# A change to a kernel

A Trainium2 kernel in raw Bass. Each change is traced through the code before it is run; then its result is given, and at the end why.

## The inputs

From the reference program:

~~~python
D_MODEL = 1024
BATCH = 1
SEQ = 512
DEPTH = 1
CHUNK = 64
N_LEFT_CHUNKS = 8
BAND = (N_LEFT_CHUNKS + 1) * CHUNK
ATT_HEADS = 8
ATT_HEAD_DIM = 64
D_ATT = ATT_HEADS * ATT_HEAD_DIM
D_CONV = D_MODEL // 2
CONV_WIDTH = 3
MAX_REL = 128
N_REL = 2 * MAX_REL + 1
EPS = 1e-6
NEG_BIG = -1e30
IN_SIZES = (D_ATT, D_ATT, D_ATT, D_ATT, D_CONV, D_CONV, D_CONV, D_CONV, D_MODEL, D_MODEL)
IN_COLS = sum(IN_SIZES)
IN_SPLITS = tuple(int(s) for s in np.cumsum(IN_SIZES)[:-1])
DEPTH_2 = 2
HEAD_DIM = 128
N_HEADS_A = 4
A_WIDTH = N_HEADS_A * HEAD_DIM
IDX_HEADS = 8
IDX_DIM = 64
IDX_TOPK_MAX = 256
N_HEADS_B = 4
GLA_DK = 64
GLA_DV = 128
GLA_GATE_RANK = 16
GLA_TAU = 16.0
B_WIDTH = N_HEADS_B * GLA_DV
N_HEADS_C = 8
C_WIDTH = N_HEADS_C * HEAD_DIM
SB_QBLOCK = 128
ROPE_THETA = 500000.0
ROPE_FRACTION = 4
D_FF = 4 * D_MODEL
N_EVEN = (DEPTH_2 + 1) // 2
N_ODD = DEPTH_2 // 2
AB_PROJ = sum(AB_SIZES)
_drawn_inputs = setup_inputs
def setup_inputs(seed=0):
    out = dict(first_inputs(seed))
    for name, value in second_inputs(seed + 1).items():
        if name != "x":
            out[name + "_2"] = value
    return out
def setup_inputs(seed=0):
    import zlib
    import numpy as np
    out = dict(_drawn_inputs(seed))
    spreads = {}
    factors = {'rel_bias': 4.642,
     'conv_b': 4.54,
     'gq_a_2': 8.0,
     'gk_a_2': 8.0,
     'b_gate_2': 2.978,
     'g_gla_2': 6.639,
     'gq_c_2': 8.0,
     'gk_c_2': 8.0}
    for name, (base, spread) in spreads.items():
        noise = np.random.default_rng([zlib.crc32(name.encode()), seed]).standard_normal(out[name].shape)
        drawn = base * np.exp(spread * noise) if base else spread * noise
        out[name] = __import__('jax').numpy.asarray(drawn.astype(out[name].dtype))
    for name, factor in factors.items():
        out[name] = (out[name] * factor).astype(out[name].dtype)
    return out
~~~

## The kernel

This version passes the check below. Parts that the changes do not touch are left out, as marked.

~~~python
from contextlib import ExitStack
import numpy as np
import concourse.bass as bass
from concourse import mybir
P = 128
S = 512
D = 1024
KC = D // P
NT = S // P
TW = 256
CH = 64
NCH = S // CH
EPS = 1e-6
# ... lines 14 to 38 left out
OFF = [0, 128, 384, 768]
# ... lines 40 to 51 left out
        self.st = Step(FFN[f], p)
# ... lines 53 to 72 left out
    def tile(self, k):
        return self._at(self.t0 + k, self.nt)
# ... lines 75 to 85 left out
        self.eng, self.sem, self.done, self.k, self.i, self.per = eng, sem, 0, 0, None, 0
# ... lines 87 to 90 left out
        self.done, self.i, self.k = self.done + n * self.per, None, 0
    def step(self, ins):
        ins.then_inc(self.sem, 1)
        if self.i is None:
            self.done += 1
            self.eng.wait_ge(self.sem, self.done)
        else:
            self.k += 1
            self.eng.wait_ge(self.sem, self.i * self.per + (self.done + self.k))
def build(nc, xT, wst, quart_d, par_d, wg_d, rb_d, small_d, mask_d, tab_d, tok_d, gain_d, twice_d, out):
    with ExitStack() as ctx:
# ... lines 102 to 113 left out
        mh, ml, oh, ol = ch, cl, nh, nl
        wide = sb("wide", [P, 16, S])
        tmp = sb("tmp", [P, 8, S])
# ... lines 117 to 125 left out
        ones = sb("ones", [P, P])
# ... lines 127 to 130 left out
        ps = {b: ctx.enter_context(nc.psum_tensor(f"ps_{b}", [P, S], F))
              for b in ("G0", "G1", "C0", "C1", "C2", "AV", "ST", "SX")}
# ... lines 133 to 139 left out
        acc = [fb[:, n, :] for n in range(2)]
# ... lines 141 to 148 left out
        TOK = [tuple(tokn[:, 8 + 20 * n + 4 * j:12 + 20 * n + 4 * j] for j in range(5)) for n in range(2)]
# ... lines 150 to 165 left out
        w_hi, w_lo = sem("w_hi"), sem("w_lo")
        done = {b: sem(f"done_{b}") for b in ps}
# ... lines 168 to 188 left out
        sq_ready, sq_added, sq_used, acc_set = (sem(n) for n in ("sq_ready", "sq_added", "sq_used", "acc_set"))
        masks_set, rt_set = sem("masks_set"), sem("rt_set")
        r_set, carried = sem("r_set"), sem("carried")
        st_x, st_y, st_applied = sem("st_x"), sem("st_y"), sem("st_applied")
# ... lines 193 to 203 left out
        use, count = {}, {}
# ... lines 205 to 221 left out
        MIDWAY = ((), (3, 4), (7, 8), (11, 12), (15, 16), (19, 20, 21))
        AFTER = ((0, 1, 2), (5, 6), (9, 10), (13, 14), (17, 18), (22, 23))
# ... lines 224 to 227 left out
        for b, key in Z:
# ... lines 229 to 275 left out
        for prev, g in ((None, 0), (8, 1), (10, None)):
            book_group(prev, g)
        for prev in (12, 14, 16, 18):
# ... lines 279 to 286 left out
        def ready(eng, key):
            b, n = use[key]
            passed(eng, done[b], n + 1)
        def release(ins, key):
            ins.then_inc(moved[use[key][0]], 1)
# ... lines 292 to 295 left out
        STAT, SQ = {}, {}
        nst = nsq = 0
        for key in ([("norm", 0), ("norm", 2), ("norm", 1)] + [("gla", p, j) for p in range(2) for j in range(2)]
                    + [("norm", 3), ("norm", 4)]
                    + [("qk", n) for n in range(8, 24)] + [("norm", 5)]):
# ... lines 301 to 304 left out
        ADD_OF = {0: 0, 2: 8, 3: 24, 4: 32, 5: 40}
# ... lines 306 to 337 left out
        def _(sp):
# ... lines 339 to 356 left out
            sp.wait_ge(w_lo, 1)
            load_half(0)
            load_half(1)
            sp.wait_ge(w_lo, 2)
# ... lines 361 to 367 left out
            def pair(i):
                for s in range(2):
                    sp.wait_ge(w_lo, i * 2 + (s - 1))
# ... lines 371 to 387 left out
            def load_tile(t):
                sp.wait_ge(w_lo, t - 1)
# ... lines 390 to 392 left out
            def part_loads(pt):
# ... lines 394 to 396 left out
                sp.wait_ge(w_lo, t0 + 3)
                load_quarter(pt, B11, flat(raw[pt.st.slot(0)]))
                sp.wait_ge(w_lo, t0 + 4)
# ... lines 400 to 448 left out
        def _(pe):
            mm = nc.tensor.matmul
            booked = {}
            def take(key):
                b, n = use[key]
                assert booked.get(b, 0) == n, (key, booked.get(b, 0), n)
                booked[b] = n + 1
                passed(pe, moved[b], n)
# ... lines 457 to 461 left out
            def need_tile(st, k):
                pe.wait_ge(w_lo, st.tile(k) + 1)
# ... lines 464 to 467 left out
            def project(st, k, tile, col, xh, xl, chunks=range(KC), xoff=0, each=None, end=False):
# ... lines 469 to 471 left out
                for c in chunks:
                    if each is not None:
# ... lines 474 to 477 left out
            def project_some(st, k, xh, xl, chunks, first, last):
                o = take_block(st, k) if first else ps[f"G{st.bank(k)}"]
                s, col = st.slot(k // 2), k % 2 * P
                for c in chunks:
                    ins = three(o[:], wh[s][:, c, col:col + P], wl[s][:, c, col:col + P], xh[:, c, :], xl[:, c, :],
                                first and c == chunks[0], last and c == chunks[-1])
                if last:
                    give_block(ins, st, k)
            def project_v(st, k, tile, half, xh=mh, xl=ml, each=None, after=None):
                o = take_block(st, k, after)
                s = st.slot(tile)
                for a in range(2):
                    t = 2 * half + a
                    for c in range(KC):
                        if each is not None:
                            each(KC * a + c)
                        last = three(o[:, a * TW:(a + 1) * TW], xh[:, c, t * P:(t + 1) * P],
                                     xl[:, c, t * P:(t + 1) * P], wh[s][:, c, :],
# ... lines 496 to 509 stand in the diff
                mm(ps["ST"][:], ones[:], acc[0], start=True, stop=True)
                for t in range(NT):
                    ins = mm(ps["SX"][:, t:t + 1], acc[0][:, t * P:(t + 1) * P], ones[:, 0:1], start=True, stop=True)
                ins.then_inc(sq_used, 1)
            def token_scales(r):
                take(("rt", 0))
                pe.wait_ge(r_set, 1)
                for t in range(NT):
                    last = mm(bank_of(("rt", 0))[:, t:t + 1], r[:, t * P:(t + 1) * P], ones[:, 0:1], start=True, stop=True)
                last.then_inc(done[use[("rt", 0)][0]], 1)
            def head_stat(key):
                q = SQ[key]
                if key[0] == "qk":
                    n = key[1] - 8
                    if n:
                        pe.wait_ge(st_x, STAT[key])
                    else:
                        pe.wait_ge(st_applied, STAT[key])
                    pe.wait_ge(sq_low, n + 1)
                    mm(ps["ST"][:], ones_r[:], sq_parts[n % 2][0], start=True, stop=False)
                    mm(ps["ST"][:], ones_r[:], sq_parts[n % 2][1], start=False, stop=True).then_inc(sq_used, 1)
                    return
                pe.wait_ge(st_applied, STAT[key])
                pe.wait_ge(sq_ready, q + 1)
                mm(ps["ST"][:], ones[:], sq[:, q % 2, :], start=True, stop=True).then_inc(sq_used, 1)
            def last_gla_stat():
# ... lines 536 to 538 left out
                mm(bank_of(("stat",))[:], ones[:], sq[:, q % 2, :], start=True, stop=True).then_inc(sq_used, 1)
                pe.sem_inc(done[use[("stat",)][0]], 1)
# ... lines 541 to 570 left out
            for b in ps:
                pe.sem_inc(done[b], 1)
# ... lines 573 to 623 left out
            with pe.Fori(0, 4) as i:
                st = Step("mix1", i)
                qs, ks = tmp[:, 0, :], tmp[:, 1, :]
                def block_(k):
                    if k % 2 == 0:
                        need_tile(st, k // 2)
                    project(st, k, k // 2, k % 2 * P, nh, nl)
# ... lines 631 to 656 left out
                def av():
# ... lines 658 to 665 left out
                    ins.then_inc(done["AV"], 1)
# ... lines 667 to 703 left out
            def perm(r, x):
                take(("perm", r))
                stands(pe, Step("index", 0), r)
                mm(ps["SX"][:], small[:, C_P:C_P + P], x, start=True, stop=True).then_inc(done["SX"], 1)
# ... lines 708 to 715 left out
            ins.then_inc(done[use[("kz",)][0]], 1)
            for k in range(4):
# ... lines 718 to 720 left out
                if k == 0:
                    settled(pe, ("kz",))
                    pe.wait_ge(twice_in, 16)
                    for key, x in ((("perm", "key"), twice_swapped), (("twice",), twice)):
                        take(key)
                        mm(bank_of(key)[:], x, wide[64:128, 15, :], start=True, stop=True).then_inc(
# ... lines 727 to 731 left out
                    last.then_inc(done[use[("iw",)][0]], 1)
                else:
                    perm(k - 1, tmp[:, 2 + (k - 1) % 2, :])
            def index_score(n):
# ... lines 736 to 739 left out
                mm(bank_of(("idx", n))[:, 0:w], wide[rows, hh // 2, t * P:(t + 1) * P], wide[rows, 4, 0:w],
                   start=True, stop=True).then_inc(done[use[("idx", n)][0]], 1)
# ... lines 742 to 745 left out
            for p in range(2):
# ... lines 747 to 753 left out
                def inside(*heads):
                    for a in heads:
                        if a:
                            pe.wait_ge(st_applied, STAT[("gla", 0, 1) if p else ("norm", 1)] + 1)
                        take(("gatt", p, a))
                    for t in range(NT):
                        for a in heads:
# ... lines 761 to 763 left out
                            if t == NT - 1:
                                last.then_inc(done[use[key][0]], 1)
                if p:
                    gate_products(p)
                for k in range(6):
# ... lines 769 to 796 left out
                    if k == 4:
# ... lines 798 to 802 left out
                        for c in range(NCH - 1):
# ... lines 804 to 810 left out
                            if c in (2, 3, 5, 6):
                                last.then_inc(done[use[key][0]], 1)
# ... lines 813 to 824 left out
                for c in range(1, NCH):
                    for a in range(2):
# ... lines 827 to 831 left out
                        if c == NCH - 1:
                            last.then_inc(done[use[key][0]], 1)
            def part_block(st, key, chunks):
                s, o = st.slot(1), bank_of(key)
                col = slice(0, P) if key == ("third",) else slice(P, 2 * P)
                for c in chunks:
                    ins = three(o[:], wh[s][:, c, col], wl[s][:, c, col], oh[:, c, :], ol[:, c, :], c == 0, c == KC - 1)
                return ins
            def attention_group(name, g, hd, prev, qk0, need, set_at=0, first_blocks=None, ahead=None):
# ... lines 841 to 844 left out
                def block_(k, tile, col, each=None):
                    if k % 2 == 0:
                        need_tile(st, tile)
                    if k < 4 and name == "stick":
                        project(st, k, tile, col, mh, ml, each=each)
                    else:
                        project_v(st, k, tile, k % 2, each=each, after=k - 2 if name == "stick" and g == 0 else None)
# ... lines 852 to 858 left out
                def upright(g, k):
                    hd, pair = 8 + 2 * g + k // 2, k % 2
                    keys = ("qT", hd), ("kT", hd)
                    if not pair:
                        if hd == 8:
                            pe.wait_ge(st_applied, STAT[("gla", 1, 0)] + 1)
# ... lines 865 to 867 left out
                    for a, key in enumerate(keys):
# ... lines 869 to 871 left out
                        if pair:
                            ins.then_inc(done[use[key][0]], 1)
                    if not pair:
                        ins.then_inc(q_turn, 1)
                def do_av(x, hh):
# ... lines 877 to 888 left out
                    last.then_inc(done[use[("av", hh)][0]], 1)
                def do_scores(x):
                    if name == "dsa":
                        settled(pe, ("qT", prev + x))
                        settled(pe, ("kT", prev + x))
                    else:
                        pe.wait_ge(x_set, set_at - 2 + 2 * x)
                    scores(prev + x, qkbuf[2 * x], qkbuf[2 * x + 1], slice(0, P))
                def do_turns(x):
                    turns(prev + x, need(prev + x))
# ... lines 899 to 901 left out
                if prev is not None:
                    do_scores(0)
                if hd is None:
                    so_, standing, mixed = ahead
                    need_tile(so_, 0)
                    for c in standing[:3]:
                        mixed(c)
                    project_some(so_, 0, oh, ol, standing[:3], True, False)
                    if name == "stick":
                        pe.wait_ge(st_applied, STAT[("qk", 23)] + 1)
                        do_scores(1)
                    for c in standing[3:]:
                        mixed(c)
                    project_some(so_, 0, oh, ol, standing[3:], False, False)
                    if name == "dsa":
                        do_scores(1)
                    c = OUT_CHUNK(prev)
                    def both(c, last):
                        mixed(c)
# ... lines 921 to 928 stand in the diff
                            part_block(so_, key, range(KC // 2))
# ... lines 930 to 939 stand in the diff
                    do_turns(0)
                    project_some(so_, 1, oh, ol, standing[4:], False, False)
                    do_turns(1)
# ... lines 943 to 947 left out
                if name == "dsa":
                    block_(0, 0, 0, None if g else last_stats)
                    if g:
# ... lines 951 to 959 stand in the diff
                    block_(3, 1, P)
                    upright(g, 0)
                    block_(4, 2, 0)
                    upright(g, 1)
                    if prev is not None:
                        do_turns(1)
                    block_(5, 2, P)
# ... lines 967 to 969 left out
                    if prev is not None:
                        do_av(1, prev + 1)
                    return
                if first_blocks is not None:
                    first_blocks()
                    head_stat(("qk", qk0))
                    block_(4, 2, 0, stat_at(8, ("qk", qk0 + 1)))
                    block_(5, 2, P, stat_at(12, ("qk", qk0 + 2)))
                    return
                if name == "stick" and g == 1:
                    block_(0, 0, 0, stat_at(2, ("qk", qk0 - 1)))
# ... lines 981 to 988 stand in the diff
                    block_(1, 0, P)
                    head_stat(("qk", qk0))
                    do_turns(0)
                    block_(2, 1, 0)
                    head_stat(("qk", qk0 + 1))
                    if prev is not None:
                        do_av(0, prev)
                        do_scores(1)
                block_(3, 1, P)
                head_stat(("qk", qk0 + 2))
                block_(4, 2, 0)
                if prev is not None:
                    do_turns(1)
                block_(5, 2, P)
                head_stat(("qk", qk0 + 3))
                if prev is not None:
# ... lines 1005 to 1018 left out
            def rest_of_output(name):
                for k in range(2, 8):
                    st = Step(name, k // 4)
                    if k % 2 == 0:
                        need_tile(st, k % 4 // 2)
# ... lines 1024 to 1030 stand in the diff
            for g in range(2):
                attention_group("dsa", g, 8 + 2 * g, 6 + 2 * g if g else None, 0, softmaxed)
            attention_group("dsa", 2, None, 10, 0, softmaxed,
                            ahead=(Step("outab", 0), [4, 5, 6, 7, 0, 1], mixed0))
            rest_of_output("outab")
            def up_block(pt, k, each=None):
                st, s, col = pt.st, pt.up_slot(k // 2), k % 2 * P
                if k % 2 == 0:
                    need_tile(st, k // 2)
                o = take_block(st, k)
                for c in range(KC):
                    if each is not None:
# ... lines 1043 to 1096 left out
            def layer(f):
                for p in range(4):
# ... lines 1099 to 1118 left out
                    if pt.first:
                        pe.wait_ge(st_applied, STAT[("norm", (3, 5)[f])] + 1)
# ... lines 1121 to 1132 left out
            def first_stick_blocks():
                st, end = Step("stick", 0), Part(0, 3)
                def some(blocks, chunks):
                    for c in chunks:
                        pe.wait_ge(n_lo, 8 * LO_OF[4] + c + 1)
                        for k in blocks:
                            o, s, col = ps[EARLY.get(k, f"G{st.bank(k)}")], st.slot(k // 2), k % 2 * P
                            ins = three(o[:], wh[s][:, c, col:col + P], wl[s][:, c, col:col + P], mh[:, c, :], ml[:, c, :],
                                        c == 0, c == KC - 1)
                            if c == KC - 1:
                                give_block(ins, st, k)
                need_tile(st, 0)
                take_block(st, 0)
                take_block(st, 1)
                some((0, 1), range(2))
                pe.wait_ge(acc_added, end.added(6))
# ... lines 1149 to 1158 stand in the diff
                some((2, 3), range(4, KC))
            layer(0)
            pe.wait_ge(masks_set, 1)
# ... lines 1162 to 1164 left out
            attention_group("stick", 4, None, 18, 0, broken, 16,
                            ahead=(Step("outc", 0), [0, 1, 2, 3, 4, 5], mixed1))
            rest_of_output("outc")
            layer(1)
        @block.scalar
        def _(act):
            A = nc.scalar.activation
            chain = Tally(act, act_step)
            def split(st, k, kb=None):
                kb = 2 * k if kb is None else kb
                s = st.slot(k + 1)
                act.wait_ge(raw_full[s], st.tile_use(k + 1) * 16 + 16)
                passed(act, done["G1"], st.block_use(kb))
                A(wh[s][:], raw[s][:], ACT.Copy).then_inc(w_hi, 1)
# ... lines 1179 to 1191 left out
            def square(key, src):
                q, m = SQ[key], STAT[key]
                after_norm = [k for k in STAT if STAT[k] == m - 1][0][0] == "norm"
                act.wait_ge(sq_used, m if after_norm else m - 1)
                high = key[0] == "qk"
                A(sq_parts[key[1] % 2][0] if high else sq[:, q % 2, :], src, ACT.Square).then_inc(sq_ready, 1)
            def rsqrt(key, root=ROOT):
                y, y2, ms = root
                act.wait_ge(st_x, STAT[key] + 1)
# ... lines 1201 to 1207 left out
            def feed(n, c, odd):
                if not isinstance(c, int):
                    act.sem_inc(carried, 1)
                A(chunk(mh, c), chunk(h, c), ACT.Copy, scale=col_at(GAIN[n], c)).then_inc(n_hi, 1)
                for a in range(2 if n == 2 else 1):
                    j, b = (c * 2 + a, a) if n == 2 else (c, odd)
                    act.wait_ge(sq_added, j + (ADD_OF[n] - 1))
                    if not isinstance(c, int):
                        act.sem_inc(carried, 1)
# ... lines 1217 to 1328 left out
                    split(st, t, 4 * t)
            def out_projection(name, n):
# ... lines 1331 to 1339 stand in the diff
                    with act.Fori(0, 2) as i:
                        part(i)
# ... lines 1342 to 1349 left out
            rsqrt(("norm", 2))
            rsqrt(("norm", 1))
# ... lines 1352 to 1365 left out
            def index_relu(n):
                t, _ = IDX[n]
                w = (t + 1) * P
                ready(act, ("idx", n))
                if n >= 2:
                    act.wait_ge(idx_acc, n - 1)
                A(sq[:, n % 2, 0:w], bank_of(("idx", n))[:, 0:w], ACT.Relu, scale=0.125).then_inc(
                    moved[use[("idx", n)][0]], 1)
            eb, qe, qm, km, kd = (wide[:, n, :] for n in range(8, 13))
            vg = wide[:, 13:15, :].rearrange("p a n -> p (a n)").rearrange("p (t n) -> p t n", t=NT)
            for p in range(2):
# ... lines 1377 to 1380 left out
                ready(act, ("gate", p))
                A(tmp[:, 2, :], ps["SX"][:], ACT.Identity, bias=par[:, BGATE + p:BGATE + p + 1]).then_inc(moved["SX"], 1)
                settled(act, ("gate", p))
                chain.step(A(tmp[:, 3, :], tmp[:, 2, :], ACT.Abs))
                chain.step(A(tmp[:, 3, :], tmp[:, 3, :], ACT.Exp, scale=-1.0))
# ... lines 1386 to 1392 stand in the diff
                    if k == 1:
                        act.wait_ge(g_scan, 3 * p + 1)
                        A(eb, tmp[:, 3, :], ACT.Exp, scale=1 / 16).then_inc(g_exp, 1)
                        act.wait_ge(g_scan, 3 * p + 2)
                        A(qm, tmp[:, 2, :], ACT.Exp, scale=1 / 16).then_inc(g_exp, 1)
# ... lines 1398 to 1403 stand in the diff
                    elif k in (2, 3):
                        values_out(wide[:, 11 + k, :], st, k, k - 2)
                    elif k == 4:
                        ready(act, ("turnk", p))
                        A(Sb[:, 0:S], ps["C0"][:], ACT.Copy).then_inc(moved["C0"], 1)
                        if p == 0:
# ... lines 1410 to 1421 stand in the diff
                    act.wait_ge(idx_acc, 24)
                for a in range(2):
                    ready(act, ("gout", p, a))
# ... lines 1425 to 1430 left out
            def attention_group(name, g, hd, prev, qk0, soft):
                st = Step(name, g)
                def evac_qk(n, k):
                    if qk0 + n >= 10:
                        act.wait_ge(st_applied, STAT[("qk", qk0 + n - 2)] + 1)
# ... lines 1436 to 1462 left out
                def raw_block(k):
# ... lines 1464 to 1470 left out
                    ss, whole = TOK[n % 2][0], sq[:, (SQ[("gla", 1, 0)] + n) % 2, :]
# ... lines 1472 to 1494 left out
                so_ = Step("outc", 0)
# ... lines 1496 to 1514 left out
                if soft:
# ... lines 1516 to 1530 left out
                    if g == 0:
                        for a in range(2):
                            act.wait_ge(o_set, a + 1)
                            A(oh[:, 6 + a, :], fb[:, a, :], ACT.Copy).then_inc(o_hi, 1)
# ... lines 1535 to 1612 left out
                if not soft and g == 3:
                    act.wait_ge(raw_full[s], so_.tile_use(1) * 16 + 16)
# ... lines 1615 to 1621 left out
            def layer(f):
# ... lines 1623 to 1710 left out
                act.wait_ge(sq_used, STAT[("norm", 4)])
# ... lines 1712 to 1728 left out
        def _(pool):
            g = nc.gpsimd
            g.memset(ones[:], 1.0).then_inc(consts_set, 1)
            def add_squares(n, c, odd):
                for a in range(2 if n == 2 else 1):
                    j, b = (c * 2 + a, a) if n == 2 else (c, odd)
                    pool.wait_ge(sq_ready, j + (SQ[("norm", n)] + 1))
                    pool.wait_ge(sq_added, j + (ADD_OF[n] - (1 if n == 2 else 0)))
                    g.tensor_tensor(acc[a], acc[a], sq[:, (SQ[("norm", n)] + b) % 2, :], ALU.add).then_inc(sq_added, 1)
            def clear(n):
                pool.wait_ge(sq_used, STAT[("norm", n)])
                for a in range(2 if n == 2 else 1):
                    g.memset(acc[a], 0.0).then_inc(acc_set, 1)
# ... lines 1742 to 1744 left out
            def normalise(rec_at, a):
                pool.wait_ge(s_rec, rec_at)
                pool.sem_inc(pool_step, 1)
# ... lines 1748 to 1773 left out
            def split(st, k):
                s = st.slot(k + 1)
                pool.wait_ge(w_hi, st.tile(k + 1) + 1)
                pool.wait_ge(w_lo, st.tile(k + 1))
                for c in range(KC):
                    ins = g.tensor_tensor(wl[s][:, c, :], raw[s][:, c, :], wh[s][:, c, :].bitcast(F), ALU.subtract)
                ins.then_inc(w_lo, 1)
# ... lines 1781 to 1879 left out
                    g.tensor_tensor(x, x, two_masks, ALU.mult).then_inc(diag_set, 1)
            for n in range(16):
# ... lines 1882 to 1887 stand in the diff
                if n >= 2:
                    pool.wait_ge(sq_used, STAT[("qk", 8 + n)] - 1)
                g.tensor_tensor(lo, whole, hi.bitcast(F), ALU.subtract).then_inc(sq_low, 1)
                if n > 4 and n % 2:
                    only_earlier(10 + n // 2)
            so_ = Step("outc", 0)
            s = so_.slot(1)
            for a, ready_ in enumerate((third_hi, w_hi)):
                pool.wait_ge(ready_, so_.tile(1) + 1 if a else 1)
                if a:
                    pool.wait_ge(w_lo, so_.tile(1))
                for c in range(a * KC // 2, (a + 1) * KC // 2):
                    ins = g.tensor_tensor(wl[s][:, c, :], raw[s][:, c, :], wh[s][:, c, :].bitcast(F), ALU.subtract)
                ins.then_inc(w_lo if a else third_lo, 1)
            only_earlier(18)
            out_squares("outc", 5)
            layer(1)
        @block.vector
        def _(dve):
# ... lines 1907 to 1909 left out
            def split(st, k, kb=None):
                s = st.slot(k + 1)
                dve.wait_ge(w_hi, st.tile(k + 1) + 1)
                v.tensor_tensor(wl[s][:], raw[s][:], wh[s][:].bitcast(F), ALU.subtract).then_inc(w_lo, 1)
            def split_part(st, k, a):
                s, x = st.slot(k + 1), slice(a * KC // 2, (a + 1) * KC // 2)
                dve.wait_ge(w_hi, st.tile(k + 1) + 1)
                ins = tt(wl[s][:, x, :], raw[s][:, x, :], wh[s][:, x, :].bitcast(F), ALU.subtract)
                if a:
                    ins.then_inc(w_lo, 1)
# ... lines 1920 to 1925 left out
            def moved_use(ins, key):
                ins.then_inc(moved[use[key][0]], 1)
# ... lines 1928 to 1931 left out
            stt, ts, tt = v.scalar_tensor_tensor, v.tensor_scalar, v.tensor_tensor
            def newton(key, y, root=ROOT):
                y0, y2, ms = root
                dve.wait_ge(st_y, STAT[key] + 1)
                step(stt(out=y2, in0=y2, scalar=-0.5, in1=ms, op0=ALU.mult, op1=ALU.mult))
                return stt(out=y, in0=y2, scalar=1.5, in1=y0, op0=ALU.add, op1=ALU.mult)
            def mean_square(key, n, eps=None):
                dve.wait_ge(sq_used, STAT[key] + 1)
                if eps is None:
                    last = key == ("gla", 1, 1)
                    return ts(LAST_ROOT[2] if last else tmp[:, 7, :], (bank_of(("stat",)) if last else ps["ST"])[:],
                              1.0 / n, EPS, ALU.mult, ALU.add)
                return stt(out=tmp[:, 7, :], in0=ps["ST"][:], scalar=1.0 / n, in1=eps, op0=ALU.mult, op1=ALU.add)
            def applied():
                v.tensor_copy(cols[:, 13:14], eps_c).then_inc(st_applied, 1)
            def rsqrt(key, n, eps=None, meanwhile=lambda: None):
                mean_square(key, n, eps).then_inc(st_x, 1)
# ... lines 1949 to 1955 left out
            def low(n, c):
                dve.wait_ge(n_hi, c + (8 * LO_OF[n] + 1))
                stt(out=chunk(ml, c), in0=chunk(h, c), scalar=col_at(GAIN[n], c), in1=chunk(mh, c).bitcast(F),
                    op0=ALU.mult, op1=ALU.subtract).then_inc(n_lo, 1)
# ... lines 1960 to 1966 left out
            for b in ps:
                dve.sem_inc(moved[b], 1)
# ... lines 1969 to 1973 left out
            def first_sum(c):
                dve.wait_ge(sq_ready, c + 1)
                if c > 1:
                    dve.wait_ge(sq_added, c)
                tt(acc[0], acc[0] if c > 1 else wide[:, 0, :], wide[:, c, :], ALU.add).then_inc(sq_added, 1)
                if c == 1:
                    dve.wait_ge(sq_added, 1)
                    dve.sem_inc(sq_added, 1)
# ... lines 1982 to 2005 left out
            mean_square(("norm", 0), D).then_inc(st_x, 1)
            newton(("norm", 0), tmp[:, 5, :]).then_inc(r_set, 1)
# ... lines 2008 to 2043 left out
            with dve.Fori(0, 4) as i:
# ... lines 2045 to 2101 left out
                dve.sem_inc(moved["AV"], 1)
            chain.end(4)
            with dve.Fori(0, 2) as i:
                st = Step("join1", i)
                chain.loop(i, 8)
                for t in range(2):
                    for c in range(2):
# ... lines 2109 to 2112 left out
                        if c == 0:
                            split_part(st, t, 0)
# ... lines 2115 to 2119 left out
                        if c == 0:
                            split_part(st, t, 1)
                        step(tt(fb[:, 0, :], fb[:, 0, :], fb[:, 1, :], ALU.add))
                        step(ts(at(nh, 0), fb[:, 0, :], 0.5, None, ALU.mult))
                        stt(out=at(nl, 0), in0=fb[:, 0, :], scalar=0.5, in1=at(nh, 0).bitcast(F), op0=ALU.mult,
                            op1=ALU.subtract).then_inc(y_lo, 1)
                        dve.wait_ge(y_lo, i * 4 + (n + 1))
            chain.end(2)
            def residual(name, n):
# ... lines 2129 to 2137 stand in the diff
                            hk = chunk(h, i * 4 + k)
                            if name == "outc" and t and not whole:
                                key = (("third",), ("fourth",))[c]
                                ready(dve, key)
                                moved_use(tt(hk, hk, bank_of(key)[:], ALU.add), key)
# ... lines 2143 to 2148 stand in the diff
                        part(i)
                else:
                    part(0, False)
# ... lines 2152 to 2158 left out
            def rope_add(r, sin, cos_part, dst):
                ready(dve, ("perm", r))
# ... lines 2161 to 2181 left out
            for k in range(5):
                if k == 2:
                    s = st.slot(2)
# ... lines 2185 to 2206 stand in the diff
                    for a, y in enumerate(final_y):
                        x = slice(a * TW, (a + 1) * TW)
                        last = stt(out=y, in0=y2[:, x], scalar=1.5, in1=y0[:, x], op0=ALU.add, op1=ALU.mult)
                    step(last)
                    applied()
                if k == 1:
                    ready(dve, ("perm", "key"))
                    moved_use(tt(tmp[:, 4, :], ps["SX"][:], tabI[1], ALU.mult), ("perm", "key"))
                    ready(dve, ("twice",))
# ... lines 2216 to 2218 left out
                    ready(dve, ("iw",))
                    moved_use(ts(iw[:].rearrange("p t n -> p (t n)"), bank_of(("iw",))[:, 0:32], 8 ** -0.5, None, ALU.mult),
# ... lines 2221 to 2233 left out
            def index_add(n):
                t, hh = IDX[n]
                w = (t + 1) * P
                settled(dve, ("idx", n))
                acc = idx[:, OFF[t]:OFF[t] + w]
                wcol = iw[:, t, hh:hh + 1]
                if hh == 0:
                    ins = ts(acc, sq[:, n % 2, 0:w], wcol, None, ALU.mult)
                else:
                    ins = stt(out=acc, in0=sq[:, n % 2, 0:w], scalar=wcol, in1=acc, op0=ALU.mult, op1=ALU.add)
                ins.then_inc(idx_acc, 1)
                dve.wait_ge(idx_acc, n + 1)
# ... lines 2246 to 2268 left out
            def head_out(p, a, meanwhile=lambda: None, scaled=lambda: None):
                key = ("gout", p, a)
                if p and a:
                    y = LAST_ROOT[0]
                    step(newton(("gla", 1, 1), y, LAST_ROOT))
                    dve.sem_inc(moved[use[("stat",)][0]], 1)
# ... lines 2275 to 2279 left out
                dve.sem_inc(st_applied, 1)
# ... lines 2281 to 2289 left out
            for p in range(2):
# ... lines 2291 to 2307 left out
                tt(wide[:, 12, :].rearrange("p (c t) -> p c t", t=CH), cum[:, :, 63:64].to_broadcast([P, NCH, CH]),
                   cum, ALU.subtract).then_inc(g_scan, 1)
                if p:
# ... lines 2311 to 2317 stand in the diff
                    if p and k == 1:
                        head_out(0, 1)
                    if k == 4:
                        select(*((2, 0, 0), (0, 0, 0))[p])
                        for c in range(NCH - 1):
                            key, col = state_bank(p, c)
                            ready(dve, key)
# ... lines 2325 to 2335 left out
                        for a in range(2):
                            key = ("gatt", p, a)
                            ready(dve, key)
# ... lines 2339 to 2342 left out
                    if p == 0 and k == 4:
                        for n in AFTER[4]:
                            index_add(n)
# ... lines 2346 to 2351 stand in the diff
                        for n in AFTER[k]:
                            index_add(n)
                    if p == 0 and k in (2, 5):
# ... lines 2355 to 2357 left out
                def meanwhile():
                    if p:
                        mean_square(("gla", 1, 1), P).then_inc(st_x, 1)
# ... lines 2361 to 2363 left out
            step(ts(gq_scaled, par[:, GQC:GQC + 1], P ** -0.5, None, ALU.mult))
            suffix = wide[:, 0:3, :].rearrange("p a n -> p (a n)")[:, 0:1280]
            def attention_group(name, g, hd, prev, qk0, soft):
# ... lines 2367 to 2439 left out
                if hd is None:
                    weights(prev, False)
                    weights(prev + 1, last=prev)
                    if soft:
                        dve.wait_ge(w_lo, TILE0["outab"] + 1)
# ... lines 2445 to 2455 left out
                if not soft and g == 0:
                    dve.wait_ge(sq_used, STAT[("norm", 4)] + 1)
                    ts(TOKEN_ROOT[2], ps["SX"][:, 0:NT], 1.0 / D, EPS, ALU.mult, ALU.add).then_inc(st_x, 1)
                    step(ts(far_eps, ps["ST"][:], EPS / D, EPS * EPS, ALU.mult, ALU.add))
                    applied()
                    newton(("norm", 4), rt, TOKEN_ROOT).then_inc(rt_set, 1)
# ... lines 2462 to 2467 left out
                    tt(wl[s][:, 6:8, :], raw[s][:, 6:8, :], wh[s][:, 6:8, :].bitcast(F), ALU.subtract).then_inc(w_lo, 1)
# ... lines 2469 to 2541 left out
            def layer(f):
                def final_add(c):
                    dve.wait_ge(y_turned, c + 1)
                    tt(h[:, c, :], h[:, c, :], ps[BACK[c]][:], ALU.add).then_inc(h_new, 1)
                    dve.wait_ge(h_new, c + 1)
                for p in range(4):
# ... lines 2548 to 2568 left out
                    for k in range(8):
                        if k % 2 == 0 and k < 6:
                            j = k // 2 + 1
                            dve.wait_ge(w_hi, st.tile(j) + 1)
                            subtract(wh[pt.up_slot(j)][:], wl[pt.up_slot(j)][:], raw[st.slot(j)][:]).then_inc(w_lo, 1)
# ... lines 2574 to 2590 left out
                    if pt.first and not f:
                        v.tensor_copy(ones_r[:], ones[:]).then_inc(masks_set, 1)
# ... lines 2593 to 2639 left out
                    subtract(wh[s][:, 4:8, :], wl[s][:, 4:8, :], raw[t % 2][:, 4:8, :]).then_inc(w_lo, 1)
                    if not pt.last:
                        add_up(6, X, 0, 1)
                final_add(0)
                final_add(1)
                low(4, 0)
# ... lines 2646 to 2657 stand in the diff
                for c in range(4, KC):
                    low(4, c)
                    if c + 2 < KC:
                        final_add(c + 2)
# ... lines 2662 to 2666 left out
            residual("outc", 5)
# ... lines 2668 to 2673 left out
def wide_pair(a):
    return a.reshape(2, KC // 2, P, 2, TW).transpose(1, 3, 2, 0, 4).reshape(D, S)
def weight_stream(x):
    w, parts = x["w_in"][0], []
    Q, K, V, ZA, GB, GC, U, ZC, GA, GG = (512 * n for n in (0, 1, 2, 3, 4, 5, 6, 7, 8, 10))
    parts += [wide_pair(w[:, V:V + 512]), w[:, ZA:ZA + 512], w[:, GA:GA + D]]
# ... lines 2680 to 2707 left out
    whole = tiles(np.concatenate(parts, 1))
    assert whole.shape[0] in (N_TILES, N_TILES - 1), whole.shape
    if whole.shape[0] < N_TILES:
        whole = np.concatenate([whole, np.zeros((1,) + whole.shape[1:], whole.dtype)], 0)
# ... lines 2712 to 2770 left out
~~~

## The check

Each version is built for the chip and then run in the instruction-level simulator with its race detector on. The run must end, and the outputs must be finite and agree with the reference within bounds. A version can fail by a data race, a semaphore race, a deadlock, NaN or inf, wrong values, a read of memory that it has not written, or a refusal by the build. The simulator fills memory that was never written with NaN and refuses most reads of bytes that still belong to an earlier tile. The race detector takes semaphore waits and drains, with what follows from them, as order. Queue order serves between TensorE's matmuls and transposes, except in the row-tile case below; on another engine it does not order a compute instruction's write after an earlier compute instruction's read, whatever the distance. It also counts as data races, when nothing orders them, two engines on one PSUM bank and 32-partition quadrant, reads included; two matmuls from different row tiles of one tiling mode into one bank and quadrant; and two Pool instructions in which different Q7 cores both read or both write the same 16 partitions, the cores being counted from each operand's start partition. A wait on an engine's compute instruction covers its earlier compute instructions. Most reads of SBUF or PSUM bytes last written under another tensor's name are refused, padding included.

## Change 1, to the kernel above

~~~diff
--- before.py
+++ after.py
@@ -496,14 +496,15 @@
                                      wl[s][:, c, :], c == 0, c == KC - 1)
                 give_block(last, st, k)
             def norm_stat(n):
-                pe.wait_ge(sq_added, ADD_OF[n] + (2 * KC if n == 2 else KC))
-                if n == 2:
-                    take(("sum2",))
-                    mm(ps["AV"][:], ones[:], acc[1], start=True, stop=True).then_inc(done["AV"], 1)
-                    pe.sem_inc(sq_used, 1)
+                pe.wait_ge(sq_added, ADD_OF[n] + (2 * KC - 1 if n == 2 else KC))
                 if n:
                     pe.wait_ge(st_applied, STAT[("norm", n)])
                 mm(ps["ST"][:], ones[:], acc[0], start=True, stop=True).then_inc(sq_used, 1)
+                if n == 2:
+                    take(("sum2",))
+                    pe.wait_ge(sq_added, ADD_OF[n] + 2 * KC)
+                    mm(ps["AV"][:], ones[:], acc[1], start=True, stop=True).then_inc(sq_used, 1)
+                    pe.sem_inc(done["AV"], 1)
             def norm_and_token_stat(n):
                 pe.wait_ge(sq_added, ADD_OF[n] + KC)
                 pe.wait_ge(st_applied, STAT[("norm", n)])
@@ -921,8 +922,9 @@
                         for k in range(2):
                             project_some(so_, k, oh, ol, [c], False, last)
                     if name == "stick":
-                        project_some(so_, 1, oh, ol, standing, True, False)
+                        project_some(so_, 1, oh, ol, standing[:4], True, False)
                         do_turns(0)
+                        project_some(so_, 1, oh, ol, standing[4:], False, False)
                         pe.wait_ge(third_lo, 1)
                         for key in (("third",), ("fourth",)):
                             take(key)
@@ -930,10 +932,7 @@
                         do_turns(1)
                         do_av(0, prev)
                         do_av(1, prev + 1)
-                        need_tile(so_, 1)
-                        part_block(so_, ("third",), (4, 5))
                         both(c, False)
-                        part_block(so_, ("fourth",), (4, 5))
                         both(c + 1, True)
                         return
                     project_some(so_, 1, oh, ol, standing[:4], True, False)
@@ -951,9 +950,7 @@
                         upright(0, 2)
                         upright(0, 3)
                     block_(1, 0, P)
-                    if prev is not None:
-                        do_turns(0)
-                    block_(2, 1, 0)
+                    block_(2, 1, 0, (lambda c: do_turns(0) if c == 5 else None) if g else None)
                     if prev is not None:
                         do_av(0, prev)
                         do_scores(1)
@@ -981,8 +978,8 @@
                     block_(1, 0, P)
                     do_turns(0)
                     block_(2, 1, 0, stat_at(3, ("qk", qk0)))
+                    do_scores(1)
                     head_stat(("qk", qk0 + 1))
-                    do_scores(1)
                     do_av(0, prev)
                 else:
                     block_(0, 0, 0)
@@ -1024,7 +1021,7 @@
                     if name == "outc" and k in (2, 3):
                         key = (("third",), ("fourth",))[k - 2]
                         take_block(st, k)
-                        part_block(st, key, (6, 7)).then_inc(done[use[key][0]], 1)
+                        part_block(st, key, range(KC // 2, KC)).then_inc(done[use[key][0]], 1)
                         pe.sem_inc(done[f"G{st.bank(k)}"], 1)
                     else:
                         project(st, k % 4, k % 4 // 2, k % 2 * P, oh, ol)
@@ -1149,10 +1146,9 @@
                 for f in range(4, KC):
                     pe.wait_ge(h_new, f - 3)
                     turn_back(f, BACK[f])
-                some((0, 1), (2,))
                 need_tile(st, 1)
-                some((2, 3), range(3))
-                some((0, 1, 2, 3), (3,))
+                some((2, 3), range(2))
+                some((0, 1, 2, 3), (2, 3))
                 some((0, 1), (4, 5, 6))
                 norm_and_token_stat(4)
                 some((0, 1), (7,))
@@ -1331,9 +1327,10 @@
                 act.wait_ge(sq_used, STAT[("norm", n)])
                 def part(i, whole=True):
                     st = Step(name, i)
+                    tile_at = {(0 if whole else -1): 0, (2 if whole or name != "outc" else 1): 1}
                     for k in range(4):
-                        if k == 2 or whole and k == 0:
-                            split(st, k // 2)
+                        if k in tile_at:
+                            split(st, tile_at[k], 2 * tile_at[k])
                         stands(act, st, k)
                         feed(n, i * 4 + k, k % 2)
                 if name == "out1":
@@ -1386,7 +1383,7 @@
                 A(tmp[:, 3, :], tmp[:, 3, :], ACT.Ln, bias=1.0).then_inc(g_log, 1)
                 for k in range(6):
                     if p == 0:
-                        for n in MIDWAY[k]:
+                        for n in MIDWAY[k][2 if k == 5 else 0:]:
                             index_relu(n)
                     if k == 4:
                         split(st, 2)
@@ -1398,6 +1395,8 @@
                         A(km, tmp[:, 2, :], ACT.Exp, scale=-1 / 16).then_inc(g_exp, 1)
                         act.wait_ge(g_scan, 3 * p + 3)
                         A(kd, kd, ACT.Exp, scale=1 / 16).then_inc(g_exp, 1)
+                        if p == 0:
+                            index_relu(AFTER[1][0])
                         split(st, 1)
                         if p:
                             rsqrt(("gla", 0, 1))
@@ -1410,12 +1409,15 @@
                             for n in AFTER[4]:
                                 index_relu(n)
                         functions(TANH)
+                        if p == 0:
+                            for n in MIDWAY[5][:2]:
+                                index_relu(n)
                         if p:
                             act.wait_ge(st_applied, STAT[("gla", 0, 1)] + 1)
                         stands(act, st, k)
                         A(tmp[:, 5, :], Sb[:, 512:1024], ACT.Tanh, scale=0.5).then_inc(g_silu, 1)
                     if p == 0 and k != 4:
-                        for n in AFTER[k]:
+                        for n in AFTER[k][1 if k == 1 else 0:]:
                             index_relu(n)
                 split(Step("dsa", 0) if p else Step("gla", 1), 0)
                 if p == 0:
@@ -1882,6 +1884,8 @@
                 st, q = Step("stick", n // 4), SQ[("qk", 8 + n)]
                 whole, (hi, lo) = sq[:, q % 2, :], sq_parts[n % 2]
                 stands(pool, st, n % 4)
+                if n == 1:
+                    pool.wait_ge(w_lo, st.tile(2) + 1)
                 g.tensor_tensor(whole, tmp[:, n % 2, :], tmp[:, n % 2, :], ALU.mult).then_inc(sq_whole, 1)
                 pool.wait_ge(sq_whole, n + 1)
                 pool.wait_ge(sq_ready, q + 1)
@@ -2129,9 +2133,8 @@
                 def part(i, whole=True):
                     st = Step(name, i)
                     for t in range(2):
-                        if name == "outc" and t and not whole:
-                            dve.wait_ge(w_lo, st.tile(2))
-                        if t or whole:
+                        sooner = name == "outc" and not whole
+                        if whole or t and not sooner:
                             split(st, t)
                         for c in range(2):
                             k = 2 * t + c
@@ -2143,6 +2146,9 @@
                                 dve.sem_inc(moved[f"G{st.bank(k)}"], 1)
                             else:
                                 moved_block(tt(hk, hk, ready_block(st, k), ALU.add), st, k)
+                            if sooner and k == 1:
+                                dve.wait_ge(w_lo, st.tile(2))
+                                split(st, 1)
                             low(n, i * 4 + k)
                 if name == "out1":
                     with dve.Fori(0, 2) as i:
@@ -2185,22 +2191,23 @@
                     dve.wait_ge(w_hi, st.tile(2) + 1)
                     tt(wl[s][:, :, 0:P], raw[s][:, :, 0:P], wh[s][:, :, 0:P].bitcast(F), ALU.subtract).then_inc(w_lo, 1)
                 if k == 0:
-                    split(st, 0)
-                    ready(dve, ("sum2",))
+                    split_part(st, 0, 0)
+                    dve.wait_ge(sq_used, STAT[("norm", 2)] + 1)
+                    step(ts(tmp[:, 4, :], ps["ST"][:], EPS / D, EPS * EPS, ALU.mult, ALU.add))
                     dve.wait_ge(sq_used, STAT[("norm", 1)] + 1)
-                    step(ts(tmp[:, 4, :], ps["ST"][:], EPS / D, EPS * EPS, ALU.mult, ALU.add))
                     stt(out=tmp[:, 7, :], in0=ps["AV"][:], scalar=1.0 / D, in1=tmp[:, 4, :], op0=ALU.mult,
                         op1=ALU.add).then_inc(st_x, 1)
+                    split_part(st, 0, 1)
                     newton(("norm", 2), r2).then_inc(r_set, 1)
                     dve.wait_ge(r_set, 2)
                     dve.sem_inc(moved["AV"], 1)
                     dve.sem_inc(st_applied, 1)
-                    mean_square(("norm", 1), D).then_inc(st_x, 1)
                 if k:
                     moved_block(tt(tmp[:, 3 - k % 2, :], ready_block(st, k - 1), r2, ALU.mult), st, k - 1)
                 else:
                     ready(dve, ("kz",))
                     moved_use(tt(wide[:, 15, :], bank_of(("kz",))[:], r2, ALU.mult), ("kz",))
+                    mean_square(("norm", 1), D).then_inc(st_x, 1)
                     y0, y2, ms = ROOT
                     dve.wait_ge(st_y, STAT[("norm", 1)] + 1)
                     step(stt(out=y2, in0=y2, scalar=-0.5, in1=ms, op0=ALU.mult, op1=ALU.mult))
@@ -2311,7 +2318,7 @@
                     select(1, 1, 0)
                 for k in range(6):
                     if p == 0:
-                        for n in MIDWAY[k]:
+                        for n in MIDWAY[k][2 if k == 5 else 0:]:
                             index_add(n)
                     if k < 2 and (k or not p):
                         query_key(k)
@@ -2346,6 +2353,9 @@
                         close_index(2)
                     if k >= 4:
                         moved_block(tt(so[k - 4], ready_block(st, k), r2, ALU.mult), st, k)
+                    if p == 0 and k == 4:
+                        for n in MIDWAY[5][:2]:
+                            index_add(n)
                     if k == 4:
                         silu(p, 0)
                     if p == 0 and k != 4:
@@ -2646,12 +2656,12 @@
                 final_add(2)
                 low(4, 1)
                 add_up(6, X, 0, 1)
-                low(4, 2)
-                final_add(3)
                 dve.wait_ge(second_hi, 1)
                 subtract(wh[1 - s][:, 0:4, :], wl[1 - s][:, 0:4, :], raw[1 - t % 2][:, 0:4, :])
                 dve.wait_ge(w_hi, t + 2)
                 subtract(wh[1 - s][:, 4:8, :], wl[1 - s][:, 4:8, :], raw[1 - t % 2][:, 4:8, :]).then_inc(w_lo, 1)
+                final_add(3)
+                low(4, 2)
                 low(4, 3)
                 final_add(4)
                 final_add(5)
~~~

### Trace

1. The hunks, in order.
- H1 `norm_stat`: for n = 2 the ST matmul comes first; `sq_used` moves onto the AV matmul; `done["AV"]` becomes `pe.sem_inc`.
- H2, H3, H6: stick tail; block 1 is split around `do_turns(0)`; chunks 4, 5 of "third" and "fourth" move to `rest_of_output`.
- H4: `do_turns(0)` inside `block_(2)` for dsa g = 1.
- H5: `do_scores(1)` before `head_stat(qk0 + 1)`.
- H7: chunk order in `first_stick_blocks`; `n_lo`, `w_lo`.
- H8: ScalarE `split` at k = 1 for outc part 0; `w_hi`, `done["G1"]`.
- H9 to H11, H16, H17: order of `index_relu` and `index_add`; `sq`, `idx_acc`.
- H12: a Pool wait on `w_lo`.
- H13, H14: VectorE `split` moved in `residual`.
- H15: index step k = 0; `sq_used`, `st_x`, ST, AV, `tmp[:, 7]`.
- H18: `final_add(3)` and `low(4, 2)` after the subtracts.

2. H1, counts. The key order gives `STAT[("norm", 2)]` = 1 and `STAT[("norm", 1)]` = 2. For n = 2, `ADD_OF` = 8 and j = 2c + a, so add j raises `sq_added` to 9 + j. The last `acc[0]` add is j = 14, giving 23 = 8 + 2·8 − 1. The last `acc[1]` add is j = 15, giving 24, the second wait. Both operands are complete when read. `sq_used` goes to 2 on the ST matmul and to 3 on the AV matmul, each at completion.

3. H1 with H15, readers. VectorE reads ST after `wait_ge(sq_used, STAT[("norm", 2)] + 1)` = 2 and AV after `STAT[("norm", 1)] + 1` = 3. Both are increments attached to the matmuls. The waiter of `done["AV"]`, `ready(dve, ("sum2",))`, is removed. The Trainium skill, "PSUM — Partial Sum Buffer", warns that a sequencer increment is no completion signal; a later `take` of AV waits on `moved["AV"]`, which VectorE raises after `wait_ge(r_set, 2)`, after its AV read. The count on `done["AV"]` stays one per use.

4. H15, `tmp[:, 7, :]`. The `stt` writes it and raises `st_x` to 2; ScalarE's `rsqrt` waits for 2; `newton` waits `st_y` ≥ 2 and reads `ms` in a `step`. `mean_square(("norm", 1))` overwrites it later, after `wait_ge(r_set, 2)`, which covers those reads. It raises `st_x` to 3, still before the `st_y` wait for 3. `split_part(st, 0, 0)` and `(st, 0, 1)` cover chunks 0:4 and 4:8 with one `w_lo` increment, as `split` gave. Could `ready(dve, ("kz",))` need `st_x` = 3? The kz lines are left out; the printed PE waits on `st_x` lie only in `head_stat` for "qk".

5. H2, H3, H6. `standing[:4]` starts the group at chunk 0 with first true; `standing[4:]` = [4, 5] adds without start; `both(c + 1, True)` stops it. `mixed` ran for all six chunks earlier. "third" and "fourth" get 0..3 in the group and 4..7 in `rest_of_output`: each chunk once, stop at 7. The removed `need_tile(so_, 1)` guarded `wl[s][:, 4:8]`. At k = 2, `rest_of_output` runs `need_tile(st, k % 4 // 2)` = tile 1 of `Step("outc", 0)` before `part_block`, which restores that wait.

6. H4, H5. Does a transpose in the middle of an open G group clear its bits? The banks of `turns` are in lines left out; tile 1 is awaited at k = 2 before `each` can fire, and `each(5)` fires once over 0..15. In H5 `do_scores(1)` waits `x_set` ≥ `set_at`, which belongs to the previous group's head; the producer lines are left out.

7. H7. Blocks 0, 1: chunks 0, 1, then 2, 3, then 4..6, 7. Blocks 2, 3: 0, 1, then 2, 3, then 4..7. Each chunk once, each with its `n_lo` wait. PE now waits for tile 1 before chunk 2; VectorE (H18) raises that `w_lo` before `low(4, 2)`, needing only `second_hi` and `w_hi`. `final_add(3)` waits `y_turned`; PE's `turn_back(7)` waits `h_new` ≥ 4, which comes from `final_add(3)`, now behind the subtracts. Those depend on ScalarE copies whose waits are left out; no printed line ties them to PE progress past `turn_back`. `low(4, 3)` still follows `final_add(3)` and its wait.

8. H8, H13, H14. For whole parts `tile_at` = {0: 0, 2: 1}, unchanged; for outab part 0, {−1, 2}, unchanged. For outc part 0 ScalarE splits at k = 1 with kb = 2, the old default. VectorE splits after moving block 1: `wait_ge(w_lo, st.tile(2))`, then `w_hi` ≥ `st.tile(2) + 1`. ScalarE's split precedes `stands(act, st, 1)` and waits `done["G1"]` by `block_use(2)`, a PE event before block 2. `low(n, 1)` then waits `n_hi` from `feed` at k = 1, which needs block 1 moved, already done. No cycle forms.

9. H9 to H11, ScalarE order for p = 0. k = 1: 3, 4, then 5 (added), split, then 6. k = 4: 15, 16, 17, 18, 19, 20. k = 5: 21, 22, 23. All 24 appear once and ascending. Relu 5 waits `idx_acc` ≥ 4, add 3, which VectorE issues at the head of k = 1. Relu 6 waits ≥ 5, likewise.

10. H16, H17, VectorE order at k = 4. 15, 16 at the head; 17, 18 after the "gatt" reads; then `moved_block(tt(so[0], ready_block(st, 4), ...))`; then 19, 20; then `silu(0, 0)`. Relu 19 waits `idx_acc` ≥ 18 (add 17), relu 20 ≥ 19 (add 18); both are issued before VectorE blocks on 19. ScalarE's `stands(act, st, 4)` follows relu 20 and waits for the move, issued before add 19. `silu` waits on the Tanh after that. `sq[:, n % 2]` stays guarded by the `n - 1` wait.

11. Where does PE issue scores 19 and 20? The PE lines are left out; PE is unchanged here. If they fall inside block 5, PE needs only tile 2's split and a free G bank by the printed helpers; the split precedes at k = 4. Scores 19 and 20 take banks freed by VectorE's reads of the "state" blocks at k = 4, ahead of its add 19. Nothing printed makes them wait on `g_silu` or on block 4's later users.

12. H12. Pool waits `w_lo` ≥ `tile(2) + 1` at n = 1, for `Step("stick", 0)`. The increment at 2467 on VectorE follows the norm 4 statistics. Does it need Pool's `sq_low` = 2? PE waits for that in `stat_at(8, ...)` inside `block_(4, 2, 0)`, after `need_tile(st, 2)`, the same `w_lo` value. So PE already required that value before using `sq_low` = 2. `head_stat(qk0)` needs only n = 0, ahead of the new wait.

13. Weighing. No printed line yields a certain fault. The riskiest new access is VectorE's read of `ps["AV"]` without `ready(dve, ("sum2",))`; it is closed by `dve.wait_ge(sq_used, STAT[("norm", 1)] + 1)` against the increment on the AV matmul. Remaining doubt lies in deadlocks through unseen PE lines (steps 7, 11) and the banks of `turns`. The version is expected to pass.

Verdict before the run: it passes the check (chance of passing: 66 in 100).

### Result

The version passed the check. It also gave the right result on a Trainium2 chip.

## Why change 1 passed

A near version failed with a semaphore race:

~~~text
SemaphoreRace: DVE (I-12054) waits for semaphore $205 sq_used >= 2, which can be met by PE (I-1359) (incremented it to 2) and also by PE (I-1363) (incremented it to 3): on hardware the wait may pass after either.
~~~

From that version to this one:

~~~diff
--- before.py
+++ after.py
@@ -504,6 +504,6 @@
                     take(("sum2",))
                     pe.wait_ge(sq_added, ADD_OF[n] + 2 * KC)
-                    mm(ps["AV"][:], ones[:], acc[1], start=True, stop=True).then_inc(done["AV"], 1)
-                    pe.sem_inc(sq_used, 1)
+                    mm(ps["AV"][:], ones[:], acc[1], start=True, stop=True).then_inc(sq_used, 1)
+                    pe.sem_inc(done["AV"], 1)
             def norm_and_token_stat(n):
                 pe.wait_ge(sq_added, ADD_OF[n] + KC)
@@ -2195,5 +2195,5 @@
                     dve.wait_ge(sq_used, STAT[("norm", 2)] + 1)
                     step(ts(tmp[:, 4, :], ps["ST"][:], EPS / D, EPS * EPS, ALU.mult, ALU.add))
-                    ready(dve, ("sum2",))
+                    dve.wait_ge(sq_used, STAT[("norm", 1)] + 1)
                     stt(out=tmp[:, 7, :], in0=ps["AV"][:], scalar=1.0 / D, in1=tmp[:, 4, :], op0=ALU.mult,
                         op1=ALU.add).then_inc(st_x, 1)
~~~

The weakest place is `sq_used` in `norm_stat(2)`, where VectorE waits for 2 before reading `ps["ST"]`. Here both increments ride on matmuls: ST raises it to 2, AV to 3. The Trainium skill, "PSUM — Partial Sum Buffer", states that matmuls start and complete in program order, so 2 always means ST has landed, and 3 means AV has.

The near version put `done["AV"]` on the AV matmul and followed it with `pe.sem_inc(sq_used, 1)`. The same page gives the rule: an increment made by the sequencer waits only for dispatch, not completion. It can land while the ST matmul is in flight and meet `wait_ge(sq_used, STAT[("norm", 2)] + 1)`. The message agrees: two PE increments can meet `sq_used >= 2`; I-1359 is likely the ST matmul, I-1363 the `sem_inc`.

The kernel before the change had that `sem_inc` too, but its printed VectorE wait there was for 3, which needs both increments, and AV was read behind `ready(dve, ("sum2",))`.

Now `done["AV"]` is the bare increment, so the AV read waits on `sq_used` ≥ `STAT[("norm", 1)] + 1` = 3 instead. A stale ST read in the near version on a chip: not run.

The trace in hindsight. Step 3 decided it: both waits, 2 and 3, are met by increments attached to matmuls, and the waiter of `done["AV"]` is gone. It did not state why the two increments are ordered, namely in-order matmul completion. Step 12 misnumbers VectorE's printed `w_lo` increment, which stands at line 2468, not 2467. Steps 4, 6, 7 and 11 rested on left-out lines (kz, the banks of `turns`, the `x_set` producer, ScalarE's copy waits, PE's score order); step 12 guessed what precedes VectorE's `w_lo` increment, and step 8 assumed what `stands` and `block_use` do. The run ended with right values, which settles the deadlock doubts of steps 7, 11 and 12 and the bank doubt of step 6 for these inputs.

To carry over. When a new wait targets an intermediate value of a semaphore that TensorE raises twice in a row, check that the later increment is ordered after the earlier one or after the wait, as it is when both are attached to matmuls; a bare `sem_inc` can land before the earlier matmul completes. When an increment becomes a bare `sem_inc`, check that no reader of that matmul's output still relies on it alone, unless TensorE has waited for that matmul or drained before the `sem_inc`.
